# A change to a kernel

A Trainium2 kernel in raw Bass. Each change is traced through the code before it is run; then its result is given, and at the end why.

## The inputs

From the reference program:

~~~python
D_MODEL = 1024
BATCH = 1
SEQ = 512
DEPTH = 2
N_HEADS = 16
HEAD_DIM = D_MODEL // N_HEADS
D_FF = -(-8 * D_MODEL // (3 * 256)) * 256
N_A_LAYERS = DEPTH // 2
N_B_LAYERS = DEPTH - N_A_LAYERS
BLOCK = 128
ROPE_THETA = 10000.0
NORM_EPS = 1e-6
DILATED_BRANCHES = ((128, 1), (512, 4), (2048, 16))
DEPTH_2 = 1
CHUNK = 64
D_SHORT = D_MODEL
D_CONF = D_MODEL
SHORT_K = 3
CONF_K = 31
D_FF_2 = -(-8 * D_MODEL // (3 * 256)) * 256
N_MOD = 6
EPS = 1e-6
LN_EPS = 1e-5
SPLITS = (D_SHORT, 2 * D_SHORT, 3 * D_SHORT,
          3 * D_SHORT + D_CONF, 3 * D_SHORT + 2 * D_CONF,
          3 * D_SHORT + 2 * D_CONF + D_MODEL)
D_IN = 3 * D_SHORT + 2 * D_CONF + 2 * D_MODEL
_drawn_inputs = setup_inputs
def setup_inputs(seed=0):
    out = dict(first_inputs(seed))
    for name, value in second_inputs(seed + 1).items():
        if name != "x":
            out[name + "_2"] = value
    return out
def setup_inputs(seed=0):
    import zlib
    import numpy as np
    out = dict(_drawn_inputs(seed))
    spreads = {}
    factors = {'norm_mix': 3.285,
     'norm_kv': 8.0,
     'norm_ffn': 2.92,
     'norm_final': 2.728,
     'norm_mix_g_2': 3.016,
     'conv_conf_b_2': 27.103,
     'conf_ln_g_2': 51.937,
     'conf_ln_b_2': 183.037,
     'norm_ffn_g_2': 3.701}
    for name, (base, spread) in spreads.items():
        noise = np.random.default_rng([zlib.crc32(name.encode()), seed]).standard_normal(out[name].shape)
        drawn = base * np.exp(spread * noise) if base else spread * noise
        out[name] = __import__('jax').numpy.asarray(drawn.astype(out[name].dtype))
    for name, factor in factors.items():
        out[name] = (out[name] * factor).astype(out[name].dtype)
    return out
~~~

## The kernel

This version passes the check below. Parts that the changes do not touch are left out, as marked.

~~~python
from contextlib import ExitStack
import numpy as np
import concourse.bass as bass
from concourse import mybir
F32 = mybir.dt.float32
F32R = mybir.dt.float32r
BF16 = mybir.dt.bfloat16
ALU = mybir.AluOpType
ACT = mybir.ActivationFunctionType
P = 128
SEQ = 512
D = 1024
KD = D // P
HEADS = 16
HD = 64
PAIRS = HEADS // 2
DFF = 2816
FT = DFF // P
PARTS = (8, 8, 6)
# ... lines 20 to 23 left out
BLK = 128
# ... lines 25 to 27 left out
U_WO = (12, 62)
U_FFN = (16, 66, 140)
U_CONF, U_SHORT, U_GA, U_GB, U_CO, U_OUT = 100, 108, 120, 128, 132, 136
ADA_TILES = PARTS[0] + KD + PARTS[1]
ROWS = 4
assert ADA_TILES * 2 == 48
U_END = U_FFN[2] + (2 * FT + len(PARTS) * KD) // 2
OFF_Q = {0: 0, 1: 128, 2: 384, 3: 768}
TRI = 1280
BANKS = 5
# ... lines 38 to 42 left out
C_ID, C_ONE, C_MASK, C_COS, C_SIN, C_COUNT = 0, 128, 256, 384, 896, 1408
C_ALL = C_COUNT + TRI
V_MIX0, V_MIX1, V_KV, V_FFN0, V_FFN1, V_FIN, V_MIX2, V_CB, V_LG, V_LB, V_FFN2, V_FIN2, V_C, V_ADA = (
    0, 8, 16, 24, 32, 40, 48, 56, 64, 72, 80, 88, 96, 104)
V_SW = V_ADA + 48
V_CW = V_SW + KD * SHORT_K
V_ALL = V_CW + KD * CONF_K
M_SH1, M_SC1, M_G1, M_SH2, M_SC2, M_G2 = 0, 8, 16, 24, 32, 40
# ... lines 51 to 70 left out
def wait(eng, sem, value):
    if isinstance(value, int) and value <= 0:
        return
    eng.wait_ge(sem, value)
# ... lines 75 to 78 left out
def loop(eng, lo, hi, body, peel=False):
# ... lines 80 to 84 left out
def build_program(nc, x_t, const_d, vec_d, stream, ada_w, c_row, out_t):
    with ExitStack() as ctx:
        def sb(name, shape, dt=F32, stack=ctx):
            return stack.enter_context(nc.sbuf_tensor(name, shape, dt))
        def sem(name):
            return ctx.enter_context(nc.semaphore(name))
        h = sb("h", [P, KD, SEQ])
        xh, xl = sb("xh", [P, KD, SEQ], F32R), sb("xl", [P, KD, SEQ], F32R)
        yh, yl = sb("yh", [P, KD, SEQ], F32R), sb("yl", [P, KD, SEQ], F32R)
        raw = [sb(f"raw{s}", [P, KD, P]) for s in range(2)]
        wh = [sb(f"wh{s}", [P, KD, P], F32R) for s in range(2)]
        wl = [sb(f"wl{s}", [P, KD, P], F32R) for s in range(2)]
        con = sb("con", [P, C_ALL])
        vec = sb("vec", [P, V_ALL])
        idb, maskb = sb("idb", [P, P], BF16), sb("maskb", [P, P], BF16)
        rstd = sb("rstd", [P, SEQ])
        ssum = sb("ssum", [P, SEQ])
        sq = [sb(f"sq{s}", [P, SEQ]) for s in range(2)]
        tmp = [sb(f"tmp{s}", [P, SEQ]) for s in range(2)]
        modc = sb("modc", [P, 48])
# ... lines 105 to 108 left out
        gmc = sb("gmc", [P, 16])
        mhalf, phalf = sb("mhalf", [P, 1]), sb("phalf", [P, 1])
        gfe = sb("gfe", [P, KD])
        epsc = sb("epsc", [P, 2])
        with ExitStack() as r:
# ... lines 114 to 119 stand in the diff
            qkv = [sb(f"qkv{i}", [P, SEQ], F32, r) for i in range(3)]
            vn = sb("vn", [P, NB, P], F32, r)
# ... lines 122 to 128 left out
        acc = sb("acc", [P, KD, SEQ])
        csb, sgt = sb("csb", [P, SEQ]), sb("sgt", [P, SEQ])
        cv = sb("cv", [P, PADS + SEQ])
        G = [ctx.enter_context(nc.psum_tensor(f"G{s}", [P, SEQ], F32)) for s in range(2)]
        Z = [ctx.enter_context(nc.psum_tensor(f"Z{s}", [P, SEQ], F32)) for s in range(BANKS)]
        O = ctx.enter_context(nc.psum_tensor("O", [P, SEQ], F32))
        in_vec, in_con = sem("in_vec"), sem("in_con")
        in_h = [sem(f"in_h{n}") for n in range(KD)]
        landed = [sem("landed0"), sem("landed1")]
        w_hi, w_lo = sem("w_hi"), sem("w_lo")
        used = sem("used")
        evac = [sem("evac0"), sem("evac1")]
# ... lines 141 to 143 left out
        sq_ready, sq_added = sem("sq_ready"), sem("sq_added")
        sq2_ready, sq2_added = sem("sq2_ready"), sem("sq2_added")
        stat = sem("stat")
# ... lines 147 to 153 stand in the diff
        gfe_sum, gfe_ready = sem("gfe_sum"), sem("gfe_ready")
# ... lines 155 to 168 left out
        silu, a_raw, a_hi, a_lo = sem("silu"), sem("a_raw"), sem("a_hi"), sem("a_lo")
# ... lines 170 to 179 left out
        mix_t, mix_hi, mix_lo = sem("mix_t"), sem("mix_hi"), sem("mix_lo")
        hg_ready = sem("hg_ready")
        done_d, done_p, stored = sem("done_d"), sem("done_p"), sem("stored")
        passed = sem("passed")
        block = ctx.enter_context(nc.Block())
        def f32(ap):
            return ap.bitcast(F32)
# ... lines 187 to 191 left out
        ones = con[:, C_ONE:C_ONE + P]
# ... lines 193 to 199 stand in the diff
        FIRST_V = Z[3]
        first_sq = [sp[:, c, :] for c in range(BANKS)] + [ez[:, c, :] for c in range(KD - BANKS)]
        @block.sync
        def _(eng):
            def load(u, s):
                wait(eng, w_lo, 2 * (u - 1) + s + 1)
                g = 2 * u + s
                src = stream[g] if isinstance(g, int) else stream[bass.ds(g, 1)].rearrange("a p k c -> (a p) k c")
                eng.dma_start(raw[s][:, :, :], src).then_inc(landed[s], 16)
# ... lines 209 to 220 left out
            for which in range(2):
# ... lines 222 to 238 left out
                u, j = u + KD // 2, j + KD
# ... lines 240 to 270 stand in the diff
                        wait_apart(eng, evac[s], u + 1, passed)
                        if gains is not None:
                            eng.activation(tile(xh, n), tile(h, n), ACT.Copy,
                                           scale=col(vec, gains + n)).then_inc(x_hi, 1)
                        if gains2 is not None:
                            eng.activation(tile(x2h, n), tile(h, n), ACT.Copy,
                                           scale=col(vec, gains2 + n)).then_inc(x2_hi, 1)
                        if fin:
                            wait_apart(eng, sq2_added, n + 1, passed)
# ... lines 280 to 298 stand in the diff
                    p = 2 * i + par
# ... lines 300 to 303 left out
                    def split(j):
# ... lines 305 to 336 left out
                    if layer == 0:
# ... lines 338 to 341 left out
                        split(0)
                        if attn:
# ... lines 344 to 350 stand in the diff
                        if attn:
# ... lines 352 to 383 left out
            def sum_ada(j, s):
                eng.wait_ge(ada_times, j + 1)
                eng.activation(araw[s][:, :], araw[s][:, :], ACT.Copy, accum_out=col(adac, j)).then_inc(ada_sum, 1)
# ... lines 387 to 395 stand in the diff
                            split_hi(v + 1, 1)
                            wait_apart(eng, a_raw, n + f + 1, passed)
                            eng.activation(tile(hid, n), af[:, :], ACT.Copy).then_inc(a_hi, 1)
                        else:
# ... lines 400 to 410 stand in the diff
                                sum_ada(ROWS * w + j + s, s)
                    else:
                        with eng.Fori(0, nt) as n:
                            unit(n)
                    u, f, j = u + nt, f + nt, j + nt
                    if part < len(PARTS) - 1:
                        with eng.Fori(0, KD // ROWS) as w:
                            for s in range(ROWS):
                                split_hi(ROWS // 2 * w + u + s // 2 + 1, s % 2)
                                if which < 2 and part == 0:
                                    sum_ada(ROWS * w + j + s, s)
# ... lines 422 to 440 stand in the diff
            for n in range(KD):
# ... lines 442 to 444 left out
                eng.activation(xh[:, n, :], h[:, n, :], ACT.Copy,
                               scale=vec[:, V_MIX0 + n:V_MIX0 + n + 1]).then_inc(x_hi, 1)
# ... lines 447 to 455 left out
            residual(U_WO[1], Q_FFN1, V_FFN1)
# ... lines 457 to 472 stand in the diff
                    def step(j):
# ... lines 474 to 527 left out
            with eng.Fori(U_CO, U_CO + KD // 2) as u:
                for s in range(2):
                    n = 2 * (u - U_CO) + s
                    split_hi(u + 1, s)
# ... lines 532 to 546 stand in the diff
                if isinstance(u, int) and u >= U_END:
# ... lines 548 to 558 stand in the diff
                        eng.wait_ge(used, 2 * u + s + 1)
                        if gate is None:
                            eng.tensor_tensor(tile(h, n), G[s][:, :], tile(h, n), ALU.add).then_inc(evac[s], 1)
                        else:
                            eng.scalar_tensor_tensor(tile(h, n), G[s][:, :], col(modc, gate + n), tile(h, n),
                                                     ALU.mult, ALU.add).then_inc(evac[s], 1)
                        split_lo(u + 1, s)
                        if gains is not None:
                            eng.wait_ge(evac[s], u + 1)
# ... lines 568 to 577 stand in the diff
                eng.tensor_scalar(var4[:, :], O[:, 0:NB], 1.0 / D, eps, ALU.mult, ALU.add).then_inc(var_ready, 1)
                eng.wait_ge(root_ready, r + 1)
                eng.tensor_tensor(tmp[0][:, :].rearrange("p (b t) -> p b t", b=NB),
                                  ident.unsqueeze(1).to_broadcast([P, NB, P]),
                                  root4[:, :].unsqueeze(2).to_broadcast([P, NB, P]), ALU.mult).then_inc(diag_ready, 1)
# ... lines 583 to 710 left out
            def ffn(which, last):
                u, f = U_FFN[which], FT * which
                for part, nt in enumerate(PARTS):
# ... lines 714 to 734 left out
                    if part < len(PARTS) - 1:
                        residual(u, gate=M_G2 if which == 2 else None)
# ... lines 737 to 752 stand in the diff
                    if i > 0:
# ... lines 754 to 760 stand in the diff
                    total = chain[k % 2][:, :]
# ... lines 762 to 810 left out
            def last_of_first(u):
                eng.wait_ge(ada_sum, 2 * half)
                eng.tensor_tensor(modc[:, half:2 * half], adac[:, half:2 * half], vec[:, V_ADA + half:V_ADA + 2 * half],
                                  ALU.add).then_inc(modc_ready, 1)
                eng.wait_ge(modc_ready, 2)
                for at, scale, gain in ((0, M_SC1, V_MIX2), (KD, M_SC2, V_FFN2)):
                    eng.scalar_tensor_tensor(gmc[:, at:at + KD], modc[:, scale:scale + KD], 1.0, vec[:, gain:gain + KD],
# ... lines 818 to 832 stand in the diff
                    n = 4 * t + m
                    u = U_CONF + n
                    eng.wait_ge(used, 2 * u + 2)
# ... lines 836 to 930 left out
            def mix(u):
                for s in range(2):
# ... lines 933 to 939 left out
                    eng.tensor_tensor(tmp[s][:, :], tmp[s][:, :], tile(ma, n), ALU.add).then_inc(mix_t, 1)
                    eng.wait_ge(mix_hi, n + 1)
# ... lines 942 to 955 stand in the diff
                eng.memset(ssum[:, :], 0.0).then_inc(ss_clear, 1)
                eng.wait_ge(ss_clear, count + 1)
            def add_square(s, count):
                eng.wait_ge(sq_ready, count + 1)
                wait(eng, sq_added, count)
                eng.tensor_tensor(ssum[:, :], ssum[:, :], sq[s][:, :], ALU.add).then_inc(sq_added, 1)
            def add_second(s, n):
                eng.wait_ge(sq2_ready, n + 1)
                eng.wait_ge(sq2_added, n + 2)
                eng.tensor_tensor(ssum2, ssum2, tmp[s][:, :], ALU.add).then_inc(sq2_added, 1)
            def add_round(rnd, second=False, but_last=False):
                with eng.Fori(0, KD // 2 - but_last) as i:
                    for s in range(2):
# ... lines 969 to 988 stand in the diff
                   .then_inc(root_ready, 1)
                clear(cleared)
# ... lines 991 to 1077 left out
            eng.memset(ssum2, 0.0).then_inc(sq2_added, 2)
            inverse_root(S_FFN1, 4)
# ... lines 1080 to 1089 stand in the diff
            split_lo(U_GB + 1, 0)
            inverse_root(S_VAR, 5)
            split_lo(U_GB + 1, 1)
            for u in (U_GB + 2, U_GB + 3, U_CO):
# ... lines 1094 to 1110 stand in the diff
                        if bank is None:
                            wait(eng, evac[s], u)
                    if ready is mod_lo:
# ... lines 1114 to 1124 stand in the diff
                        product(u, s, src_h, src_l, ready, before, kt)
            def both(u, src_h, src_l, ready, before):
                for k in range(KD):
                    for s in range(2):
                        product(u, s, src_h, src_l, ready, before, ks=[k])
            def statistic(ready, count, total=ssum, at=0):
                eng.wait_ge(ready, count)
# ... lines 1132 to 1144 stand in the diff
            def attention(layer):
                base = PAIRS * layer
                x_before = 2 * KD * layer
# ... lines 1148 to 1271 left out
                slot(PAIRS // 2, 0, gemm=False)
# ... lines 1273 to 1279 stand in the diff
                        spread_root(stat_idx)
                        product(u, 1, src_h, src_l, ready, x_before, ks=range(7, KD))
                        steps(u + 1, 1, src_h, src_l, ready, x_before)
                    elif part == 0:
                        both(u, src_h, src_l, ready, x_before)
                        steps(u + 1, nt - 1, src_h, src_l, ready, x_before)
                    if which < 2 and part == 0:
                        steps(u + 2, nt - 2, src_h, src_l, ready, x_before)
# ... lines 1288 to 1294 stand in the diff
                    product(U_WO[layer], s, yh, yl, o_lo, PAIRS * layer, ks=[KD - 1])
# ... lines 1296 to 1298 left out
            ffn(0, xh, xl, yh, yl, KD, S_FFN0, KD * (Q_FFN0 + 1))
# ... lines 1300 to 1336 stand in the diff
def ffn_tiles(gate, up, down):
    g, u, at = tiles(gate), tiles(up), 0
    out = []
    for nt in PARTS:
# ... lines 1341 to 1356 left out
    stream = np.concatenate(
        [turn(qkv_a[0:8], qkv_a[8:16], qkv_a[16:24]), tiles(a["w_o_a"][0])]
        + ffn_tiles(a["w_gate"][0], a["w_up"][0], a["w_down"][0])
        + [turn(tiles(a["w_q_b"][0]), kv[0:8], kv[8:16]), tiles(a["w_o_b"][0])]
        + ffn_tiles(a["w_gate"][1], a["w_up"][1], a["w_down"][1])
        + [turn(gl_c, v_c), turn(c_s, v_s, b_s), turn(g_a, tiles(a["w_short_out_2"][0])), g_b,
# ... lines 1363 to 1383 left out
    args.append(nc.dram_tensor("out_t", [P, KD, SEQ], F32, kind="ExternalOutput").ap())
# ... lines 1385 to 1387 left out
~~~

## The check

Each version is built for the chip and then run in the instruction-level simulator with its race detector on. The run must end, and the outputs must be finite and agree with the reference within bounds. A version can fail by a data race, a semaphore race, a deadlock, NaN or inf, wrong values, a read of memory that it has not written, or a refusal by the build. The simulator fills memory that was never written with NaN and refuses most reads of bytes that still belong to an earlier tile.

## Change 1, to the kernel above

~~~diff
--- before.py
+++ after.py
@@ -114,6 +114,10 @@
             stay = sb("stay", [P, BANKS, SEQ], F32, r)
         with ExitStack() as r:
             ma, sgb = sb("ma", [P, KD, SEQ], F32, r), sb("sgb", [P, KD, SEQ], F32, r)
+        with ExitStack() as r:
+            fraw = [sb(f"fraw{s}", [P, KD, P], F32, r) for s in range(2)]
+            fwh = [sb(f"fwh{s}", [P, KD, P], F32R, r) for s in range(2)]
+            fwl = [sb(f"fwl{s}", [P, KD, P], F32R, r) for s in range(2)]
         x2h, x2l = sb("x2h", [P, KD, SEQ], F32R), sb("x2l", [P, KD, SEQ], F32R)
         with ExitStack() as r:
             qh, ql, kh, kl = [sb(n, [P, SEQ], F32R, r) for n in ("qh", "ql", "kh", "kl")]
@@ -147,7 +151,8 @@
         var_ready, root_ready = sem("var_ready"), sem("root_ready")
         diag_ready, spread = sem("diag_ready"), sem("spread")
         rstd_ready = sem("rstd_ready")
-        wide, wide_rstd, wide_ln, wide_out = sem("wide"), sem("wide_rstd"), sem("wide_ln"), sem("wide_out")
+        wide, wide_rstd, wide_ln = sem("wide"), sem("wide_rstd"), sem("wide_ln")
+        half_used, half_evac, half_sq = sem("half_used"), sem("half_evac"), sem("half_sq")
         mod_t = sem("mod_t")
         mod_hi0, mod_x1, mod_hi1 = sem("mod_hi0"), sem("mod_x1"), sem("mod_hi1")
         mod_lo = [sem("mod_lo0"), sem("mod_lo1")]
@@ -193,7 +198,12 @@
         ssum2 = con[:, C_COUNT:C_COUNT + SEQ]
         Q_IN, Q_FFN0, Q_MID, Q_FFN1, Q_FIN, Q_VAR, Q_FFN2, Q_OUT = range(8)
         S_FFN0, S_MID, S_FFN1, S_MEAN, S_VAR = range(5)
-        W_IN, W_MIX2, W_FIN, W_FFN2, W_OUT = range(5)
+        W_IN, W_MIXA, W_FINA, W_MIXB, W_FINB, W_FFNA, W_FFNB, W_OUTA, W_OUTB = range(9)
+        R_IN, R_MIXA, R_MIXB, R_FIN, R_FFNA, R_FFNB, R_OUTA, R_OUTB = range(8)
+        J_MIX, J_FFN, J_OUT = range(3)
+        HALVES = (slice(0, SEQ // 2), slice(SEQ // 2, SEQ))
+        LATE = (Z[4], Z[3])
+        FIRST = (U_CONF, U_FFN[2])
         POOL_OUT = 3
         LAST_FILL = ({0: 0, 2: 1, 10: 8, 13: 10, 15: 11, 24: 14}, {0: 0, 4: 3, 12: 8, 15: 10, 17: 11, 24: 14})
         WF = Z[3]
@@ -240,31 +250,44 @@
                 with eng.Fori(0, PARTS[1] // ROWS) as w:
                     beside_up(w)
                 at = u + PARTS[1]
+            for u, free, value in ((U_CONF, used, 2 * U_WO[1]), (U_FFN[2], mix_t, KD)):
+                with eng.Fori(at, u) as v:
+                    load(v, 0)
+                    load(v, 1)
+                eng.wait_ge(free, value)
+                for s in range(2):
+                    eng.wait_ge(w_lo, 2 * (u - 1) + s + 1)
+                    eng.dma_start(fraw[s][:, :, :], stream[2 * u + s]).then_inc(landed[s], 16)
+                at = u + 1
             with eng.Fori(at, U_END) as v:
                 load(v, 0)
                 load(v, 1)
-            for n in (3, 0, 4, 1, 5, 2, 6, 7):
-                if n < POOL_OUT:
-                    eng.wait_ge(done_p, n + 1)
-                else:
-                    eng.wait_ge(done_d, n - POOL_OUT + 1)
-                eng.dma_start(out_t[:, n, :], h[:, n, :]).then_inc(stored, 16)
-            eng.wait_ge(stored, 16 * KD)
+            for half, cols in enumerate(HALVES):
+                for n in (3, 0, 4, 5, 1, 6, 7, 2):
+                    if n < POOL_OUT:
+                        eng.wait_ge(done_p, POOL_OUT * half + n + 1)
+                    else:
+                        eng.wait_ge(done_d, (KD - POOL_OUT) * half + n - POOL_OUT + 1)
+                    eng.dma_start(out_t[:, n, cols], h[:, n, cols]).then_inc(stored, 16)
+            eng.wait_ge(stored, 2 * 16 * KD)
         @block.scalar
         def _(eng):
-            def split_hi(u, s):
+            def split_hi(u, s, behind=1):
                 if isinstance(u, int) and u >= U_END:
                     return
                 wait(eng, landed[s], 16 * (u + 1))
-                wait(eng, used, 2 * (u - 1) + s + 1)
+                wait(eng, used, 2 * (u - behind) + s + 1)
                 eng.activation(wh[s][:, :, :], raw[s][:, :, :], ACT.Copy).then_inc(w_hi, 1)
+            def split_first(u, s):
+                eng.wait_ge(landed[s], 16 * (u + 1))
+                eng.activation(fwh[s][:, :, :], fraw[s][:, :, :], ACT.Copy).then_inc(w_hi, 1)
             def square(n, s, count, src, ready, value):
                 wait_apart(eng, ready, value, passed)
                 if not isinstance(count, int) or count > 1:
                     wait_apart(eng, sq_added, count - 1, passed)
                 eng.activation(sq[s][:, :], tile(src, n), ACT.Square).then_inc(sq_ready, 1)
-            def residual(u0, rnd, gains=None, gains2=None, fin=False, last=False):
-                def pair(u, store_gain=False):
+            def residual(u0, rnd, gains=None, gains2=None, fin=False, last=False, pairs=KD // 2):
+                def pair(u):
                     for s in range(2):
                         n = 2 * (u - u0) + s
                         split_hi(u + 1, s)
@@ -280,19 +303,33 @@
                             eng.activation(tmp[s][:, :], tile(h, n), ACT.Square,
                                            scale=col(gfe, n)).then_inc(sq2_ready, 1)
                         square(n, s, 8 * rnd + n, h, evac[s], u + 1)
-                        if store_gain:
+                        if last:
                             eng.activation(tile(acc, n), tile(h, n), ACT.Copy,
                                            scale=col(vec, V_FIN2 + n)).then_inc(hg_ready, 1)
-                with eng.Fori(u0, u0 + KD // 2 - last) as u:
-                    pair(u, last)
-                if last:
-                    pair(u0 + KD // 2 - 1)
-            def inverse_root(idx, total, out, eps, between):
+                with eng.Fori(u0, u0 + pairs) as u:
+                    pair(u)
+            def half_square(u, joint, rnd, s, half, second=False):
+                n, cols = KD - 2 + s, HALVES[half]
+                if half:
+                    eng.wait_ge(half_evac, 2 * joint + s + 1)
+                else:
+                    eng.wait_ge(evac[s], u + 1)
+                if second:
+                    eng.wait_ge(sq2_added, n + 1)
+                    eng.activation(tmp[s][:, cols], h[:, n, cols], ACT.Square, scale=gfe[:, n:n + 1]).then_inc(sq2_ready, 1)
+                    return
+                eng.wait_ge(sq_added, KD * rnd + n - 1)
+                sq_op = eng.activation(sq[s][:, cols], h[:, n, cols], ACT.Square)
+                if s and half:
+                    sq_op.then_inc(sq_ready, 2)
+                else:
+                    sq_op.then_inc(half_sq, 1)
+            def inverse_root(idx, rdx, total, out, eps, between, cols=slice(0, SEQ)):
                 eng.wait_ge(wide, idx + 1)
-                eng.activation(between[:, :], total[:, :], ACT.Ln, bias=epsc[:, eps:eps + 1],
+                eng.activation(between[:, cols], total[:, cols], ACT.Ln, bias=epsc[:, eps:eps + 1],
                                scale=1.0 / D).then_inc(wide_ln, 1)
-                eng.wait_ge(wide_ln, idx + 1)
-                eng.activation(out[:, :], between[:, :], ACT.Exp, scale=-0.5).then_inc(wide_rstd, 1)
+                eng.wait_ge(wide_ln, rdx + 1)
+                eng.activation(out[:, cols], between[:, cols], ACT.Exp, scale=-0.5).then_inc(wide_rstd, 1)
             def attention(layer):
                 base = PAIRS * layer
                 def slot(i, par, gemm=True, attn=True):
@@ -344,7 +381,7 @@
                             copy_turned(1, 1)
                         else:
                             eng.wait_ge(gfe_sum, 2)
-                            inverse_root(W_IN, O, rstd, 0, csb)
+                            inverse_root(W_IN, R_IN, O, rstd, 0, csb)
                             eng.preload_act_table_set("sigmoid_and_others")
                         if gemm:
                             copy_hi(qh, 0)
@@ -387,9 +424,10 @@
             def ffn(which, hid, last):
                 u, f = U_FFN[which], FT * which
                 for part, nt in enumerate(PARTS):
-                    def unit(n):
+                    def unit(n, split=True):
                         v = n + u
-                        split_hi(v + 1, 0)
+                        if split:
+                            split_hi(v + 1, 0)
                         if which < 2:
                             eng.wait_ge(evac[0], v + 1)
                             eng.activation(si[:, :], gs[:, :], ACT.Silu).then_inc(silu, 1)
@@ -400,11 +438,16 @@
                             eng.wait_ge(used, 2 * v + 1)
                             eng.wait_ge(evac[1], v)
                             eng.activation(sgt[:, :], G[0][:, :], ACT.Silu).then_inc(evac[0], 1)
-                            split_hi(v + 1, 1)
+                            if split:
+                                split_hi(v + 1, 1)
                             wait_apart(eng, evac[1], v + 1, passed)
                             eng.activation(tile(hid, n), csb[:, :], ACT.Copy).then_inc(a_hi, 1)
                     j = ADA_TILES * which + (PARTS[0] + KD) * part
-                    if which < 2 and part < 2:
+                    if which == 2 and part == 0:
+                        unit(0, False)
+                        with eng.Fori(1, nt) as n:
+                            unit(n)
+                    elif which < 2 and part < 2:
                         with eng.Fori(0, nt // ROWS) as w:
                             for s in range(ROWS):
                                 unit(ROWS * w + s)
@@ -422,19 +465,19 @@
                     else:
                         last(u)
                     u += KD // 2
-            def modulated(rnd, shift, hi):
-                r = KD // 2 * rnd
-                for i in range(KD // 2):
+            def modulated(rnd, half, shift, hi, pairs=range(KD // 2)):
+                r, cols = KD // 2 * (2 * rnd + half), HALVES[half]
+                for i in pairs:
                     n = 2 * i
                     eng.wait_ge(mod_t, 2 * (r + i) + 1)
-                    eng.activation(hi[:, n, :], Z[n % 4][:, :], ACT.Identity,
+                    eng.activation(hi[:, n, cols], Z[n % 4][:, cols], ACT.Identity,
                                    bias=modc[:, shift + n:shift + n + 1]).then_inc(mod_hi0, 1)
                     eng.wait_ge(mod_t, 2 * (r + i) + 2)
                     wait(eng, mod_lo[1], r + i)
-                    eng.activation(tmp[1][:, :], Z[1][:, :], ACT.Identity,
+                    eng.activation(tmp[1][:, cols], Z[1][:, cols], ACT.Identity,
                                    bias=modc[:, shift + n + 1:shift + n + 2]).then_inc(mod_x1, 1)
                     eng.wait_ge(mod_x1, r + i + 1)
-                    eng.activation(hi[:, n + 1, :], tmp[1][:, :], ACT.Copy).then_inc(mod_hi1, 1)
+                    eng.activation(hi[:, n + 1, cols], tmp[1][:, cols], ACT.Copy).then_inc(mod_hi1, 1)
             eng.preload_act_table_set("natural_log_exp_and_others")
             split_hi(0, 0)
             eng.wait_ge(in_vec, 16)
@@ -457,16 +500,34 @@
             def last_of_first(u):
                 eng.preload_act_table_set("natural_log_exp_and_others")
                 eng.wait_ge(gfe_ready, 1)
-                residual(u, Q_FIN, fin=True)
+                residual(u, Q_FIN, fin=True, pairs=KD // 2 - 1)
             ffn(1, yh, last_of_first)
-            inverse_root(W_MIX2, O, O, 1, rstd)
-            inverse_root(W_FIN, WF, WF, 0, csb)
-            modulated(0, M_SH1, xh)
-            with eng.Fori(U_CONF, U_CONF + KD) as u:
-                split_hi(u + 1, 0)
+            for s in range(2):
+                split_first(U_CONF, s)
+            for s in range(2):
+                half_square(U_CONF - 1, J_MIX, Q_FIN, s, 0, second=True)
+            for s in range(2):
+                half_square(U_CONF - 1, J_MIX, Q_FIN, s, 0)
+            half_square(U_CONF - 1, J_MIX, Q_FIN, 0, 1, second=True)
+            half_square(U_CONF - 1, J_MIX, Q_FIN, 0, 1)
+            inverse_root(W_MIXA, R_MIXA, O, rstd, 1, csb, HALVES[0])
+            modulated(0, 0, M_SH1, xh, pairs=(0,))
+            half_square(U_CONF - 1, J_MIX, Q_FIN, 1, 1, second=True)
+            half_square(U_CONF - 1, J_MIX, Q_FIN, 1, 1)
+            modulated(0, 0, M_SH1, xh, pairs=(1, 2, 3))
+            inverse_root(W_MIXB, R_MIXB, O, rstd, 1, csb, HALVES[1])
+            split_hi(U_CONF + 1, 0, behind=2)
+            modulated(0, 1, M_SH1, xh)
+            split_hi(U_CONF + 1, 1, behind=2)
+            inverse_root(W_FINB, R_FIN, Z[4], WF, 0, csb)
+            def gate_conf(u):
                 eng.wait_ge(used, 2 * u + 1)
                 eng.wait_ge(evac[1], u)
                 eng.activation(sgt[:, :], G[0][:, :], ACT.Sigmoid).then_inc(evac[0], 1)
+            gate_conf(U_CONF)
+            with eng.Fori(U_CONF + 1, U_CONF + KD) as u:
+                split_hi(u + 1, 0)
+                gate_conf(u)
                 split_hi(u + 1, 1)
             with eng.Fori(0, KD // 2) as i:
                 for par in range(2):
@@ -532,15 +593,30 @@
                     wait_apart(eng, mix_t, n + 1, passed)
                     eng.activation(tile(xh, n), tmp[s][:, :], ACT.Copy).then_inc(mix_hi, 1)
             eng.preload_act_table_set("natural_log_exp_and_others")
-            residual(U_OUT, Q_FFN2)
-            inverse_root(W_FFN2, O, O, 0, rstd)
-            modulated(1, M_SH2, yh)
+            residual(U_OUT, Q_FFN2, pairs=KD // 2 - 1)
+            for s in range(2):
+                split_first(U_FFN[2], s)
+            for s in range(2):
+                half_square(U_FFN[2] - 1, J_FFN, Q_FFN2, s, 0)
+            half_square(U_FFN[2] - 1, J_FFN, Q_FFN2, 0, 1)
+            inverse_root(W_FFNA, R_FFNA, O, rstd, 0, csb, HALVES[0])
+            modulated(1, 0, M_SH2, yh, pairs=(0,))
+            half_square(U_FFN[2] - 1, J_FFN, Q_FFN2, 1, 1)
+            modulated(1, 0, M_SH2, yh, pairs=(1, 2, 3))
+            inverse_root(W_FFNB, R_FFNB, O, rstd, 0, csb, HALVES[1])
+            split_hi(U_FFN[2] + 1, 0, behind=2)
+            modulated(1, 1, M_SH2, yh)
+            split_hi(U_FFN[2] + 1, 1, behind=2)
             def last_of_second(u):
                 eng.preload_act_table_set("natural_log_exp_and_others")
-                residual(u, Q_OUT, last=True)
+                residual(u, Q_OUT, last=True, pairs=KD // 2 - 1)
             ffn(2, xh, last_of_second)
-            inverse_root(W_OUT, O, O, 0, rstd)
-            eng.activation(tmp[0][:, :], rstd[:, :], ACT.Exp, scale=-0.5).then_inc(wide_out, 1)
+            for s in range(2):
+                half_square(U_END - 1, J_OUT, Q_OUT, s, 0)
+            half_square(U_END - 1, J_OUT, Q_OUT, 0, 1)
+            inverse_root(W_OUTA, R_OUTA, O, tmp[0], 0, rstd, HALVES[0])
+            half_square(U_END - 1, J_OUT, Q_OUT, 1, 1)
+            inverse_root(W_OUTB, R_OUTB, O, tmp[0], 0, rstd, HALVES[1])
         @block.vector
         def _(eng):
             def split_lo(u, s):
@@ -548,11 +624,31 @@
                     return
                 eng.wait_ge(w_hi, 2 * u + s + 1)
                 eng.tensor_tensor(wl[s][:, :, :], raw[s][:, :, :], f32(wh[s][:, :, :]), ALU.subtract).then_inc(w_lo, 1)
+            def split_first(u, s):
+                eng.wait_ge(w_hi, 2 * u + s + 1)
+                eng.wait_ge(w_lo, 2 * u + s)
+                eng.tensor_tensor(fwl[s][:, :, :], fraw[s][:, :, :], f32(fwh[s][:, :, :]), ALU.subtract).then_inc(w_lo, 1)
+            def half_residual(u, joint, s, half, gate=None):
+                n, cols = KD - 2 + s, HALVES[half]
+                if half:
+                    eng.wait_ge(used, 2 * u + s + 1)
+                else:
+                    eng.wait_ge(half_used, 2 * joint + s + 1)
+                total = (LATE if half else G)[s][:, HALVES[0]]
+                if gate is None:
+                    new = eng.tensor_tensor(h[:, n, cols], total, h[:, n, cols], ALU.add)
+                else:
+                    new = eng.scalar_tensor_tensor(h[:, n, cols], total, modc[:, gate + n:gate + n + 1], h[:, n, cols],
+                                                   ALU.mult, ALU.add)
+                if half:
+                    new.then_inc(half_evac, 1)
+                else:
+                    new.then_inc(evac[s], 1)
             def operand_lo(hi, lo, n, gain, hi_sem, lo_sem, count):
                 eng.wait_ge(hi_sem, count + 1)
                 eng.scalar_tensor_tensor(tile(lo, n), tile(h, n), gain, f32(tile(hi, n)), ALU.mult,
                                          ALU.subtract).then_inc(lo_sem, 1)
-            def residual(u0, gate=None, x_before=None, x2_before=None, gains=None, gains2=None, last=False):
+            def residual(u0, gate=None, x_before=None, x2_before=None, gains=None, gains2=None, pairs=KD // 2):
                 def pair(u):
                     for s in range(2):
                         n = 2 * (u - u0) + s
@@ -568,10 +664,8 @@
                             operand_lo(xh, xl, n, col(vec, gains + n), x_hi, x_lo, x_before + n)
                         if gains2 is not None:
                             operand_lo(x2h, x2l, n, col(vec, gains2 + n), x2_hi, x2_lo, x2_before + n)
-                with eng.Fori(u0, u0 + KD // 2 - last) as u:
+                with eng.Fori(u0, u0 + pairs) as u:
                     pair(u)
-                if last:
-                    pair(u0 + KD // 2 - 1)
             def statistic(idx, eps, between=None):
                 r = idx - (idx > S_MEAN)
                 eng.wait_ge(stat, idx + 1)
@@ -737,16 +831,16 @@
                     else:
                         last(u)
                     u += KD // 2
-            def modulated(rnd, gm, shift, hi, lo):
-                r = KD // 2 * rnd
+            def modulated(rnd, half, gm, shift, hi, lo, between=None):
+                r, cols = KD // 2 * (2 * rnd + half), HALVES[half]
                 def scaled(bank, n):
-                    eng.scalar_tensor_tensor(bank[:, :], h[:, n, :], gmc[:, gm + n:gm + n + 1], O[:, :], ALU.mult,
-                                             ALU.mult).then_inc(mod_t, 1)
+                    eng.scalar_tensor_tensor(bank[:, cols], h[:, n, cols], gmc[:, gm + n:gm + n + 1], rstd[:, cols],
+                                             ALU.mult, ALU.mult).then_inc(mod_t, 1)
                 def even_lo(i):
                     n = 2 * i
                     eng.wait_ge(mod_hi0, r + i + 1)
-                    eng.scalar_tensor_tensor(lo[:, n, :], Z[n % 4][:, :], modc[:, shift + n:shift + n + 1],
-                                             f32(hi[:, n, :]), ALU.add, ALU.subtract).then_inc(mod_lo[0], 1)
+                    eng.scalar_tensor_tensor(lo[:, n, cols], Z[n % 4][:, cols], modc[:, shift + n:shift + n + 1],
+                                             f32(hi[:, n, cols]), ALU.add, ALU.subtract).then_inc(mod_lo[0], 1)
                 for i in range(KD // 2):
                     wait(eng, mod_lo[0], r + i - 1)
                     scaled(Z[2 * i % 4], 2 * i)
@@ -754,7 +848,18 @@
                         even_lo(i - 1)
                     wait(eng, mod_x1, r + i)
                     scaled(Z[1], 2 * i + 1)
+                    if i == 0 and between is not None:
+                        half_residual(*between)
                 even_lo(KD // 2 - 1)
+            def joint(u, j, rnd, root, gate, gm, shift, hi, lo):
+                for s in range(2):
+                    split_first(u + 1, s)
+                for s in range(2):
+                    half_residual(u, j, s, 0, gate)
+                half_residual(u, j, 0, 1, gate)
+                for half in range(2):
+                    eng.wait_ge(wide_rstd, root + half + 1)
+                    modulated(rnd, half, gm, shift, hi, lo, between=None if half else (u, j, 1, 1, gate))
             chain = Z
             def taps(t, part, parts):
                 for k in range(-(-CONF_K * part // parts), -(-CONF_K * (part + 1) // parts)):
@@ -818,15 +923,14 @@
                                              ALU.add, ALU.mult).then_inc(gmc_ready, 1)
                 eng.wait_ge(gmc_ready, 1)
                 eng.tensor_tensor(gmc[:, 0:KD], gmc[:, 0:KD], vec[:, V_FIN:V_FIN + KD], ALU.mult).then_inc(gmc_ready, 1)
-                residual(u)
+                residual(u, pairs=KD // 2 - 1)
             ffn(1, last_of_first)
             def output(n):
                 eng.scalar_tensor_tensor(tile(h, n), tile(h, n), col(vec, V_FIN + n), WF[:, :],
                                          ALU.mult, ALU.mult).then_inc(y_ready, 1)
             eng.wait_ge(gmc_ready, 3)
-            eng.wait_ge(wide_rstd, W_MIX2 + 1)
-            modulated(0, 0, M_SH1, xh, xl)
-            eng.wait_ge(wide_rstd, W_FIN + 1)
+            joint(U_CONF - 1, J_MIX, 0, R_MIXA, None, 0, M_SH1, xh, xl)
+            eng.wait_ge(wide_rstd, R_FIN + 1)
             eng.wait_ge(padded, 2)
             def conf(t):
                 for m in range(4):
@@ -942,14 +1046,19 @@
                     eng.tensor_tensor(tile(xl, n), tmp[s][:, :], f32(tile(xh, n)), ALU.subtract).then_inc(mix_lo, 1)
             loop(eng, U_CO, U_CO + KD // 2, mix, peel=True)
             eng.wait_ge(y_ready, KD)
-            residual(U_OUT, gate=M_G1)
-            eng.wait_ge(wide_rstd, W_FFN2 + 1)
-            modulated(1, KD, M_SH2, yh, yl)
-            ffn(2, lambda u: residual(u, gate=M_G2, last=True))
-            eng.wait_ge(wide_rstd, W_OUT + 1)
-            for n in range(POOL_OUT, KD):
-                eng.scalar_tensor_tensor(h[:, n, :], h[:, n, :], vec[:, V_FIN2 + n:V_FIN2 + n + 1], O[:, :],
-                                         ALU.mult, ALU.mult).then_inc(done_d, 1)
+            residual(U_OUT, gate=M_G1, pairs=KD // 2 - 1)
+            joint(U_FFN[2] - 1, J_FFN, 1, R_FFNA, M_G1, KD, M_SH2, yh, yl)
+            ffn(2, lambda u: residual(u, gate=M_G2, pairs=KD // 2 - 1))
+            for s in range(2):
+                half_residual(U_END - 1, J_OUT, s, 0, M_G2)
+            half_residual(U_END - 1, J_OUT, 0, 1, M_G2)
+            for half, cols in enumerate(HALVES):
+                eng.wait_ge(wide_rstd, R_OUTA + half + 1)
+                for n in range(POOL_OUT, KD):
+                    if half == 0 and n == POOL_OUT + 1:
+                        half_residual(U_END - 1, J_OUT, 1, 1, M_G2)
+                    eng.scalar_tensor_tensor(h[:, n, cols], h[:, n, cols], vec[:, V_FIN2 + n:V_FIN2 + n + 1],
+                                             tmp[0][:, cols], ALU.mult, ALU.mult).then_inc(done_d, 1)
         @block.gpsimd
         def _(eng):
             def clear(count):
@@ -969,20 +1078,18 @@
                         if second:
                             add_second(s, 2 * i + s)
                         add_square(s, 2 * i + s + 8 * rnd)
-                if but_last:
-                    if second:
-                        add_second(0, KD - 2)
-                    add_square(0, KD - 2 + 8 * rnd)
             def clear_after(idx, rnd):
                 eng.wait_ge(wide, idx + 1)
-                eng.wait_ge(sq_added, 8 * rnd + KD - 1)
-                eng.memset(ssum[:, :], 0.0).then_inc(sq_added, 1)
+                eng.wait_ge(sq_added, 8 * rnd + KD - 2)
+                eng.memset(ssum[:, :], 0.0).then_inc(sq_added, 2)
             def modulated(rnd, hi, lo):
-                r = KD // 2 * rnd
-                for i in range(KD // 2):
-                    n = 2 * i + 1
-                    eng.wait_ge(mod_hi1, r + i + 1)
-                    eng.tensor_tensor(lo[:, n, :], tmp[1][:, :], f32(hi[:, n, :]), ALU.subtract).then_inc(mod_lo[1], 1)
+                for half, cols in enumerate(HALVES):
+                    r = KD // 2 * (2 * rnd + half)
+                    for i in range(KD // 2):
+                        n = 2 * i + 1
+                        eng.wait_ge(mod_hi1, r + i + 1)
+                        eng.tensor_tensor(lo[:, n, cols], tmp[1][:, cols], f32(hi[:, n, cols]), ALU.subtract)\
+                           .then_inc(mod_lo[1], 1)
             def inverse_root(idx, cleared):
                 eng.wait_ge(var_ready, idx + 1)
                 eng.tensor_tensor(root4[:, :], var4[:, :], mhalf[:, 0:1].to_broadcast([P, NB]), ALU.pow)\
@@ -1080,10 +1187,10 @@
             eng.wait_ge(gfe_sum, 5)
             eng.tensor_tensor(gfe[:, :], gfe[:, :], phalf[:, 0:1].to_broadcast([P, KD]), ALU.pow).then_inc(gfe_ready, 1)
             ffn(1, yh, yl, Q_FIN)
-            clear_after(W_FIN, Q_FIN)
+            modulated(0, xh, xl)
+            clear_after(W_FINB, Q_FIN)
             eng.memset(cin[:, :, 0:PADC], 0.0).then_inc(padded, 1)
             eng.memset(cv[:, 0:PADS], 0.0).then_inc(padded, 1)
-            modulated(0, xh, xl)
             with eng.Fori(U_CONF + 1, U_GB + 1) as u:
                 for s in range(2):
                     split_lo(u, s)
@@ -1094,17 +1201,21 @@
                 for s in range(2):
                     split_lo(u, s)
             add_round(Q_FFN2, but_last=True)
-            clear_after(W_FFN2, Q_FFN2)
             modulated(1, yh, yl)
+            clear_after(W_FFNB, Q_FFN2)
             ffn(2, xh, xl, Q_OUT)
-            for n in range(POOL_OUT):
-                eng.wait_ge(hg_ready, n + 1)
-                eng.wait_ge(wide_out, 1)
-                eng.tensor_tensor(h[:, n, :], acc[:, n, :], tmp[0][:, :], ALU.mult).then_inc(done_p, 1)
+            for half, cols in enumerate(HALVES):
+                for n in range(POOL_OUT):
+                    eng.wait_ge(hg_ready, n + 1)
+                    eng.wait_ge(wide_rstd, R_OUTA + half + 1)
+                    eng.tensor_tensor(h[:, n, cols], acc[:, n, cols], tmp[0][:, cols], ALU.mult).then_inc(done_p, 1)
         @block.tensor
         def _(eng):
-            def product(u, s, src_h, src_l, ready, before, kt=KD, ks=None, bank=None):
-                total = G[s] if bank is None else bank
+            def product(u, s, src_h, src_l, ready, before, kt=KD, ks=None, bank=None, half=None, at=None, first=False,
+                        done=used):
+                cols = slice(0, SEQ) if half is None else HALVES[half]
+                total = (G[s] if bank is None else bank)[:, cols if at is None else HALVES[at]]
+                hi, lo = (fwh[s], fwl[s]) if first else (wh[s], wl[s])
                 for k in (range(kt) if ks is None else ks):
                     if k == 0:
                         eng.wait_ge(w_lo, 2 * u + s + 1)
@@ -1114,11 +1225,11 @@
                         eng.wait_ge(ready[k % 2], before // 2 + k // 2 + 1)
                     else:
                         eng.wait_ge(ready, before + k + 1)
-                    eng.matmul(total[:, :], wh[s][:, k, :], src_h[:, k, :], start=k == 0, stop=False)
-                    eng.matmul(total[:, :], wh[s][:, k, :], src_l[:, k, :], start=False, stop=False)
-                    mm = eng.matmul(total[:, :], wl[s][:, k, :], src_h[:, k, :], start=False, stop=k == kt - 1)
-                    if k == kt - 1:
-                        mm.then_inc(used, 1)
+                    eng.matmul(total, hi[:, k, :], src_h[:, k, cols], start=k == 0, stop=False)
+                    eng.matmul(total, hi[:, k, :], src_l[:, k, cols], start=False, stop=False)
+                    mm = eng.matmul(total, lo[:, k, :], src_h[:, k, cols], start=False, stop=k == kt - 1)
+                    if k == kt - 1 and done is not None:
+                        mm.then_inc(done, 1)
             def steps(u0, pairs, src_h, src_l, ready, before, kt=KD):
                 with eng.Fori(u0, u0 + pairs) as u:
                     for s in range(2):
@@ -1132,13 +1243,35 @@
                 for b in range(NB):
                     mm = eng.matmul(O[:, at + b:at + b + 1], total[:, BLK * b:BLK * b + BLK], ones[:, 0:1], start=True, stop=True)
                 mm.then_inc(stat, 1)
-            def wide_sum(out, first, count, total, last, ready, value, start=True, finish=True):
-                if start:
-                    eng.wait_ge(first, count)
-                    eng.matmul(out[:, :], ones, total, start=True, stop=False)
-                if finish:
-                    eng.wait_ge(ready, value)
-                    eng.matmul(out[:, :], ones, last[:, :], start=False, stop=True).then_inc(wide, 1)
+            def wide_half(out, half, added, count, total, parts, ready):
+                cols = HALVES[half]
+                eng.wait_ge(added, count)
+                eng.matmul(out[:, cols], ones, total[:, cols], start=True, stop=False)
+                for s in range(2):
+                    eng.wait_ge(*ready[s])
+                    mm = eng.matmul(out[:, cols], ones, parts[s][:, cols], start=False, stop=s == 1)
+                mm.then_inc(wide, 1)
+            def wide_square(out, half, joint, rnd):
+                ready = [(half_sq, 3 * joint + 2 * half + s + 1) for s in range(2)]
+                if half:
+                    ready[1] = (sq_ready, KD * (rnd + 1))
+                wide_half(out, half, sq_added, KD * rnd + KD - 2, ssum, sq, ready)
+            def wide_second(out, half):
+                wide_half(out, half, sq2_added, KD, ssum2, tmp, [(sq2_ready, KD - 2 + 2 * half + s + 1) for s in range(2)])
+            def joint(u, src_h, src_l, ready, before, kt, first_sum):
+                for s in range(2):
+                    product(u, s, src_h, src_l, ready, before, kt, half=0, done=half_used)
+                product(u, 0, src_h, src_l, ready, before, kt, bank=LATE[0], half=1, at=0)
+                first_sum()
+                product(u, 1, src_h, src_l, ready, before, kt, bank=LATE[1], half=1, at=0)
+            def first_unit(u, src_h, src_l, before, sums):
+                for half in range(2):
+                    for k in range(KD):
+                        for s in range(2):
+                            product(u, s, src_h, src_l, mod_lo, before + KD * half, ks=[k], half=half, first=True,
+                                    done=used if half else None)
+                        if half == 0 and k in sums:
+                            sums[k]()
             def spread_root(idx):
                 eng.wait_ge(diag_ready, idx - (idx > S_MEAN) + 1)
                 eng.matmul(O[:, :], ones, tmp[0][:, :], start=True, stop=True).then_inc(spread, 1)
@@ -1273,7 +1406,9 @@
             def ffn(which, src_h, src_l, hid_h, hid_l, x_before, stat_idx=None, count=None, ready=x_lo):
                 u, f = U_FFN[which], FT * which
                 for part, nt in enumerate(PARTS):
-                    if part == 0 and stat_idx is not None:
+                    if part == 0 and which == 2:
+                        steps(u + 1, nt - 1, src_h, src_l, ready, x_before)
+                    elif part == 0 and stat_idx is not None:
                         product(u, 0, src_h, src_l, ready, x_before)
                         statistic(sq_added, count)
                         product(u, 1, src_h, src_l, ready, x_before, ks=range(0, 7))
@@ -1288,7 +1423,7 @@
                     elif part > 0:
                         steps(u, nt, src_h, src_l, ready, x_before)
                     u += nt
-                    steps(u, KD // 2, hid_h, hid_l, a_lo, f, nt)
+                    steps(u, KD // 2 - (which > 0 and part == 2), hid_h, hid_l, a_lo, f, nt)
                     u, f = u + KD // 2, f + nt
             def output(layer):
                 for s in range(2):
@@ -1300,37 +1435,37 @@
             attention(1)
             output(1)
             ffn(1, xh, xl, yh, yl, 3 * KD, S_FFN1, KD * (Q_FFN1 + 1))
-            mix2 = (O, sq2_added, KD + 1, ssum2, tmp[1], sq2_ready, KD)
-            fin = (WF, sq_added, KD * Q_FIN + KD - 1, ssum[:, :], sq[1], sq_ready, KD * (Q_FIN + 1))
-            wide_sum(*mix2, finish=False)
-            wide_sum(*fin, finish=False)
-            wide_sum(*mix2, start=False)
-            wide_sum(*fin, start=False)
-            both(U_CONF, xh, xl, mod_lo, 0)
-            steps(U_CONF + 1, 7 + 12, xh, xl, mod_lo, 0)
+            joint(U_CONF - 1, yh, yl, a_lo, 2 * FT - PARTS[2], PARTS[2], lambda: wide_second(O, 0))
+            eng.wait_ge(half_evac, 2 * J_MIX + 1)
+            wide_square(Z[4], 0, J_MIX, Q_FIN)
+            first_unit(U_CONF, xh, xl, 0, {2: lambda: wide_second(O, 1), 5: lambda: wide_square(Z[4], 1, J_MIX, Q_FIN)})
+            steps(U_CONF + 1, 7 + 12, xh, xl, mod_lo, KD)
             with eng.Fori(U_GA, U_GA + KD - 1) as u:
-                product(u, 0, xh, xl, mod_lo, 0)
+                product(u, 0, xh, xl, mod_lo, KD)
                 product(u, 1, yh, yl, s_lo, 0)
             u = U_GA + KD - 1
-            product(u, 0, xh, xl, mod_lo, 0)
+            product(u, 0, xh, xl, mod_lo, KD)
             product(u, 1, yh, yl, s_lo, 0, ks=range(0, 2))
             eng.wait_ge(tap_d, NV_OPS * KD)
             eng.matmul(O[:, :], ones, ssum[:, :], start=True, stop=True).then_inc(stat, 1)
             product(u, 1, yh, yl, s_lo, 0, ks=range(2, KD))
-            product(U_GB, 0, xh, xl, mod_lo, 0)
-            product(U_GB, 1, xh, xl, mod_lo, 0)
+            product(U_GB, 0, xh, xl, mod_lo, KD)
+            product(U_GB, 1, xh, xl, mod_lo, KD)
             statistic(sq_added, KD * (Q_VAR + 1))
             u = U_GB + 1
-            product(u, 0, xh, xl, mod_lo, 0, ks=range(0, 5))
+            product(u, 0, xh, xl, mod_lo, KD, ks=range(0, 5))
             spread_root(S_VAR)
-            product(u, 0, xh, xl, mod_lo, 0, ks=range(5, KD))
-            product(u, 1, xh, xl, mod_lo, 0)
-            steps(u + 1, 2, xh, xl, mod_lo, 0)
+            product(u, 0, xh, xl, mod_lo, KD, ks=range(5, KD))
+            product(u, 1, xh, xl, mod_lo, KD)
+            steps(u + 1, 2, xh, xl, mod_lo, KD)
             steps(U_CO, 4, yh, yl, u_lo, 0)
-            steps(U_OUT, 4, xh, xl, mix_lo, 0)
-            wide_sum(O, sq_added, KD * Q_FFN2 + KD - 1, ssum[:, :], sq[1], sq_ready, KD * (Q_FFN2 + 1))
-            ffn(2, yh, yl, xh, xl, KD, ready=mod_lo)
-            wide_sum(O, sq_added, KD * Q_OUT + KD - 1, ssum[:, :], sq[1], sq_ready, KD * (Q_OUT + 1))
+            steps(U_OUT, 3, xh, xl, mix_lo, 0)
+            joint(U_FFN[2] - 1, xh, xl, mix_lo, 0, KD, lambda: wide_square(O, 0, J_FFN, Q_FFN2))
+            first_unit(U_FFN[2], yh, yl, 2 * KD, {3: lambda: wide_square(O, 1, J_FFN, Q_FFN2)})
+            ffn(2, yh, yl, xh, xl, 3 * KD, ready=mod_lo)
+            joint(U_END - 1, xh, xl, a_lo, 3 * FT - PARTS[2], PARTS[2], lambda: wide_square(O, 0, J_OUT, Q_OUT))
+            eng.wait_ge(wide_ln, R_OUTA + 1)
+            wide_square(O, 1, J_OUT, Q_OUT)
 def tiles(w):
     k, n = w.shape
     return w.reshape(k // P, P, n // P, P).transpose(2, 1, 0, 3)
~~~

### Trace

1. Hunks in order.
 - Allocation: `fraw`, `fwh`, `fwl`, 24 KiB per partition, in a closed stack ahead of `x2h`, `x2l`.
 - Semaphores: `wide_out` goes; `half_used`, `half_evac`, `half_sq` come. Constants: nine `W_`, eight `R_`, `J_`, `HALVES`, `LATE = (Z[4], Z[3])`.
 - Sync: units 100 and 140 load into `fraw`; output stores by halves.
 - Scalar: `split_first`, `split_hi(behind=)`, `half_square`, `inverse_root` over columns, `modulated` per half, new orders before units 100 and 140 and at the end.
 - Vector: `split_first`, `half_residual`, `joint`, `modulated` reading `rstd` instead of `O`, output by halves.
 - Pool: rounds of three pairs, `clear_after` adding 2, `modulated` before the clear, output by halves.
 - Tensor: `product` with halves, `wide_half`, `joint`, `first_unit`, shorter `steps`.

2. Overlay. `x2h` and `x2l` take 16 KiB each, so `fraw` and `fwh` lie over `x2h` (and `ma`), and `fwl` over the first 8 KiB of `x2l` (and `sgb`); `stay` (10 KiB) covers `fraw` and 2 KiB of `fwh`. Later allocations start past `x2l`, so `cin` is not touched. Is the region free? Unit 100 loads after `used` ≥ 124, past every matmul on attention 1's inputs. Unit 140 loads after `mix_t` ≥ 8, incremented by the add that reads `ma`, whose `tmp` input comes from earlier work. Are the bytes rewritten too early? `conf` first waits `used` ≥ 2*100+2, the end of `first_unit`. The writers of `stay` and `ma` are left out; the printed lines show no conflict.

3. Weight counts. The three-pair residual at units 96 to 98 splits up to 99; `split_first(100, s)` adds w_hi 201, 202. The DMA waits w_lo ≥ 199+s, which unit 99's splits give; vector waits w_hi and `w_lo` ≥ 200+s. Load of unit 101 waits w_lo ≥ 201+s, so the two landings on `landed[s]` never overlap. `split_hi(101, s, behind=2)` waits used ≥ 199+s: the last reader of `wh[s]` is unit 99, because 100 reads `fwh`. Pool starts at 101, the scalar loop at split 102. At 140, `unit(0, False)` skips the splits already made and `Fori(1, nt)` resumes. Counts agree.

4. `joint` at 99. G[0], G[1] columns 0:256 give half_used 1, 2; Z[4] gives used 199, Z[3] gives 200. Vector's halves wait exactly these: evac[s] becomes 100 after half 0, half_evac 1, 2 after half 1. `before` is 44-6 = 38 with kt 6, reaching a_lo 44; at 173 it is 60 to 66; at 139 mix_lo 1 to 8. The shortened `steps` omit exactly one pair.
 Can the tensor engine overwrite Z[4] while vector reads it? `eng.wait_ge(half_evac, 2 * J_MIX + 1)` closes this. At 139, Z[3] was WF: vector waits `y_ready` ≥ 8 before the residual whose evac the tensor engine waits on.

5. Statistics. Pool adds n = 0..5: sq_added = 8r+6, sq2_added = 2+6 = 8. `half_square` waits for 8r+5 and 8r+6, the last reads of sq[0] and sq[1]. half_sq goes 1 (s0,h0), 2 (s1,h0), 3 (s0,h1); the fourth adds 2 to sq_ready, 8(r+1). `ready` asks for 1, 2, then 3 and 8(r+1). For the second norm sq2_ready is 7, 8, 9, 10, as asked. `clear_after` lifts sq_added to 8(r+1) after both sums.

6. Wide order: second h0 (2), square h0 (3), second h1 (4), square h1 (5). Scalar waits 2, 4, 5. Later 6, 7, 8, 9 match FFNA to OUTB. Roots: MIXA 2, MIXB 3, FIN 4, FFN 5, 6, OUT 7, 8; vector and pool wait these values.

7. Does an O half get written while scalar reads the other? The Trainium skill's PSUM page says two engines on one bank and quadrant collide even at disjoint columns. At 100 the sum of half 1 follows k=2, which needs mod_lo[0] ≥ 2, hence MIXA's `rstd`, hence the Ln finished. At 140 it follows k=3 alike. At the end there is no such product, and `eng.wait_ge(wide_ln, R_OUTA + 1)` (7) closes it. Z[4] is read by scalar only after wide 5; WF is written after vector's Z[3] read via half_evac 2, sq_ready, wide.

8. Written bits. The same page says a start matmul clears the bank's bits, not data. Half 1 in G[s], O or Z[4] starts only when half 0's group there is complete, so no open partial sum is cut. The interleaved s use separate banks.

9. `modulated`. r is 0, 4, 8, 12; mod_lo targets in `first_unit` are 1..4 then 5..8, with `before` 0 and 8; later calls use KD. At 140, 16 and 24. Z[0] for half 1 waits mod_lo[0] ≥ 3 (even_lo(2)), Z[2] waits 4, Z[1] waits mod_x1 ≥ 4. tmp[1] half 0 is overwritten after wide 2, half 1 after wide 4; the second square of n=7 half 1 goes to the other columns than pool reads. Does `h` reach vector late? Its half 1 reads follow wide_rstd of the B root, which passed through half_evac.

10. Cycle check. Scalar: pair 0, then square (1,1) needing half_evac 2. Vector issues this residual right after its two `scaled` of i=0, needing used 200. Tensor gives 200 after wide second h0, which needs sq2_ready 8, issued by scalar before MIXA. Tensor's wait for half_evac 1 is met by vector before it waits for the root. Pool's clear needs wide 5, reached at k=5 of half 0. No cycle.

11. Scratch. `csb` is now FFN's intermediate; scalar has by then waited on vector's evac and pool's sq_added in that round. `rstd` and `tmp[0]` at the end: last printed readers precede by the same chains. `acc` still holds n = 0..5, pool needs 0..2. Vector's in-place n=3 starts after the OUTA root, which scalar issues after reading those tiles; half_residual(1,1) at n=4 lets OUTB proceed.

12. Stores: done_d 1..5 then 6..10, done_p 1..3 then 4..6, 16 stores of 16 = 256. Halves are disjoint columns.

13. Removed names: `wide_sum` and `W_OUT` uses are replaced in the printed lines; whether a left-out line names them is not shown. New operands are SBUF or PSUM, fp32 or float32r, for scalar and vector, SBUF only for pool; the matmuls over column halves write 256 columns within a bank.

14. Weighing: no fault was found. The riskiest access is the O half 1 sum at the end, beside scalar's Ln on half 0, closed by `eng.wait_ge(wide_ln, R_OUTA + 1)`; next is the overlay at 140, closed by `mix_t` ≥ 8. What remains open lies in the left-out users of `stay`, `csb` and `wide_sum`. The forecast is a pass.

Verdict before the run: it passes the check (chance of passing: 82 in 100).

### Result

The version passed the check. It also gave the right result on a Trainium2 chip.

## Why change 1 passed

A near version failed with a data race:

~~~text
PsumBankConflict: PSUM bank conflict (core 0): Activation READ(O) and the earlier PE WRITE(O) both use PSUM bank 7, partitions 0-31, and nothing orders them: the earlier instruction is PE instruction #9428 and engine Activation is only synchronized with PE instructions through #9409.
Prior Instruction I-12672 :  PE Matmult wait:S[sq_added]>=62 out=[dt.float32@O_set+256:[[512, 128], [1, 256]]] in=[dt.float32@ssum_set+256:[[512, 128], [1, 256]], dt.float32@con_set+128:[[2688, 128], [1, 128]]] start_tensor_calc=True stop_tensor_calc=False tile_size=(128, 128) tile_position=(0, 0) 
[cut]
~~~

From that version to this one:

~~~diff
--- before.py
+++ after.py
@@ -1465,4 +1465,5 @@
             ffn(2, yh, yl, xh, xl, 3 * KD, ready=mod_lo)
             joint(U_END - 1, xh, xl, a_lo, 3 * FT - PARTS[2], PARTS[2], lambda: wide_square(O, 0, J_OUT, Q_OUT))
+            eng.wait_ge(wide_ln, R_OUTA + 1)
             wide_square(O, 1, J_OUT, Q_OUT)
 def tiles(w):
~~~

The weakest place is the last statistic. `wide_square(O, 0, J_OUT, Q_OUT)` fills columns 0:256 of O, and the scalar engine's `Ln` for W_OUTA reads them. `wide_square(O, 1, J_OUT, Q_OUT)` then writes columns 256:512 of the same bank. Disjoint columns do not help: the Trainium skill's PSUM page has two engines collide on one bank and quadrant, and the message applies the same rule to bank 7, partitions 0-31.

The first matmul of half 1 waits only for `sq_added` >= 8*7+6 = 62, which the six pool additions meet early. `eng.wait_ge(wide_ln, R_OUTA + 1)` waits for 7, the count that this `Ln` gives on completion.

The near version lacks exactly that line. Its message names the PE write at `O_set+256` with `wait:S[sq_added]>=62`, so the second sum's first matmul. The Activation read is likely the OUTA `Ln`; the message does not name it. The numbers fit: the last product has 6*3 = 18 matmuls, and 9409+18+1 = 9428, so the scalar engine was synchronised through the end of half 0's sum.

In the two earlier joints the second O sum follows a product step on `mod_lo`, which depends on the half 0 root and so on its `Ln`.

The trace in hindsight. The forecast was right. Step 7 decided it: it asked whether one half of O is written while the scalar engine reads the other, saw that no `mod_lo` product protects the last sum, and closed it with `wide_ln` at 7; step 14 named this as the riskiest access. The near version's race bears it out. Steps 2, 11 and 13 lean partly on left-out lines: the users of `stay` and `ma`, earlier readers of `csb`, and any remaining use of `wide_sum`. The pass settles these doubts for the simulator, and the chip run gave the right result.

To carry over. When a sum over a whole PSUM bank is split into column halves, check for each half that the other engine's read of the first half is ordered before the first matmul of the second or after its last. Do it separately at every site, since a product that orders them at one may be missing at the last.
